# A change to a kernel

A Trainium2 kernel in Tile. Each change is traced through the code before it is run; then its result is given, and at the end why.

## The inputs

From the reference program:

~~~python
D_MODEL = 1024
BATCH = 1
SEQ = 1024
DEPTH = 2
GRID_W = 64
CTX_LEN = 256
HEAD_DIM = 64
NORM_EPS = 1e-6
ATT_HEADS = 4
ATT_KV_HEADS = 2
ATT_GROUP = ATT_HEADS // ATT_KV_HEADS
ATT_WIDTH = ATT_HEADS * HEAD_DIM
WINDOW = 128
ATT_BLOCK = 128
ROPE_BASE = 10000.0
SSD_HEADS = 6
SSD_HEAD_DIM = 64
SSD_GROUPS = 2
SSD_STATE = 128
SSD_CHUNK = 128
SSD_CONV_W = 5
SSD_D_INNER = SSD_HEADS * SSD_HEAD_DIM
SSD_CONV_CH = SSD_D_INNER + 2 * SSD_GROUPS * SSD_STATE
DN_HEADS = 6
DN_HEAD_K = 64
DN_HEAD_V = 64
DN_CHUNK = 64
DN_CONV_W = 5
DN_D_K = DN_HEADS * DN_HEAD_K
DN_D_V = DN_HEADS * DN_HEAD_V
DN_CONV_CH = 2 * DN_D_K + DN_D_V
D_MIX = ATT_WIDTH + SSD_D_INNER + DN_D_V
D_FF = 4 * D_MODEL
IN_SIZES = (ATT_WIDTH, ATT_KV_HEADS * HEAD_DIM, ATT_KV_HEADS * HEAD_DIM,
            SSD_CONV_CH, SSD_D_INNER, 2 * SSD_HEADS,
            DN_CONV_CH, DN_D_V, 2 * DN_HEADS, 2 * DN_HEADS)
D_IN = sum(IN_SIZES)
kernel_name = 'hymba_ssd_swa_gdn_prefix_dit'
~~~

The reference program's inputs, by name, type and shape:

~~~text
x: float32 [1, 1024, 1024]
c: float32 [1, 1024]
ctx: float32 [1, 256, 1024]
c_ctx: float32 [1024]
w_ada: float32 [2, 1024, 6144]
b_ada: float32 [2, 6144]
norm_g: float32 [2, 4, 1024]
w_in: float32 [2, 1024, 3364]
w_out: float32 [2, 1024, 1024]
attn_sink: float32 [2, 4]
ssd_conv_w: float32 [2, 896, 5]
ssd_conv_b: float32 [2, 896]
ssd_A_log: float32 [2, 2, 6]
ssd_dt_bias: float32 [2, 2, 6]
ssd_D: float32 [2, 6]
ssd_norm_g: float32 [2, 384]
dn_conv_w: float32 [2, 1152, 5]
dn_A_log: float32 [2, 2, 6]
dn_dt_bias: float32 [2, 2, 6]
dn_norm_g: float32 [2, 64]
w_mlp1: float32 [2, 1024, 4096]
w_mlp2: float32 [2, 4096, 1024]
~~~

## The kernel

This version passes the check below. Parts that the changes do not touch are left out, as marked.

~~~python
from contextlib import ExitStack
import numpy as np
import concourse.bass as bass
import concourse.tile as tile
from concourse import mybir
from concourse._compat import with_exitstack
F32 = mybir.dt.float32
F32R = mybir.dt.float32r
BF16 = mybir.dt.bfloat16
AF = mybir.ActivationFunctionType
ALU = mybir.AluOpType
AX = mybir.AxisListType
MULT, ADD, SUB, MAX = ALU.mult, ALU.add, ALU.subtract, ALU.max
# ... lines 14 to 16 left out
T = LT + LC
# ... lines 18 to 21 left out
NU = T // 128
# ... lines 23 to 26 left out
CN = ("ident", "ones", "uinc", "linc", "ustr", "lstr", "uinc64", "linc64", "perm", "tri", "ustr64", "lstr64", "pair", "neg", "amp", "amn")
NF = 10
UB = ((0, 1, 2, 9, 3), (8, 4, 7, 5, 6))
UPOS = {u: (b, i) for b, us in enumerate(UB) for i, u in enumerate(us)}
def _consts():
# ... lines 32 to 36 left out
    c["ones"] = (p >= 0) & (f >= 0)
# ... lines 38 to 43 left out
    c["pair"] = same
# ... lines 45 to 66 left out
        ps = row if d < 32 else col
# ... lines 68 to 72 left out
def _fm(w, cols):
    w = w[:, :, cols]
    n = w.shape[2] // 128
    return np.ascontiguousarray(w.reshape(DEPTH, KB, 128, n, 128).transpose(0, 3, 2, 1, 4))
def _rows(v):
    return np.broadcast_to(v.reshape(DEPTH, 1, -1), (DEPTH, 128, int(np.prod(v.shape[1:]))))
def _prep(i):
# ... lines 80 to 107 left out
    o["prm"] = np.concatenate([_rows(f[n]) for n in (
# ... lines 109 to 114 left out
def rfirst(c):
    return 3 - c if c < 4 else 23 - c
@with_exitstack
def kernel_body(ctx: ExitStack, tc: tile.TileContext, a: dict, out: bass.AP, dbg=None):
    nc = tc.nc
    V, S, G, P = nc.vector, nc.scalar, nc.gpsimd, nc.tensor
    PSUM = bass.MemoryType.PSUM
    dram = ctx.enter_context(tc.tile_pool(name="dram", bufs=1, space=bass.MemoryType.DRAM))
    cp = ctx.enter_context(tc.tile_pool(name="cp", bufs=1))
    mp = ctx.enter_context(tc.tile_pool(name="mp", bufs=1))
# ... lines 125 to 127 left out
    C = {n: cst[:, i] for i, n in enumerate(CN[:NF])}
    identb = cp.tile([128, 128], BF16, name="identb")
    V.tensor_copy(out=identb, in_=C["ident"])
    CB, CR = {}, {}
    with tc.tile_pool(name="cs0", bufs=1) as c0:
# ... lines 133 to 138 left out
    pair = CR["pair"].bitcast(F32)
# ... lines 140 to 145 left out
    S.activation(out=sc, in_=sc, func=AF.Silu)
    wp = ctx.enter_context(tc.tile_pool(name="wp", bufs=3))
# ... lines 148 to 152 left out
        S.copy(out=wh, in_=raw)
        eng.tensor_tensor(out=wl, in0=raw, in1=wh.bitcast(F32), op=SUB)
        return [w.rearrange("p (a b) -> p a b", b=128) for w in (wh, wl)]
    def proj(src, pss, xs, eng):
        for g in range(2):
            wh, wl = split_w(src[:, 4 * g:4 * g + 4].rearrange("p a b -> p (a b)"), eng)
            for ci, ps in pss.items():
                n = CHUNKS[ci][1]
                for k in range(4):
                    for j, (w_, x_) in enumerate(((wh, xs[ci][0]), (wh, xs[ci][1]), (wl, xs[ci][0]))):
                        P.matmul(out=ps[:, :n], lhsT=w_[:, k], rhs=x_[:, 4 * g + k, :n],
# ... lines 164 to 171 left out
        V.tensor_scalar(out=ngt, in0=ngt, scalar1=-1.0, scalar2=None, op0=MULT)
        mods[l] = [mod, bt, ngt, {}, {}]
    def ada(l, g, ap_, pp, sbp=None):
        mod, bt, ngt, s1s, ggs = mods[l]
        ps = pp.tile([128, 512], F32, tag="aps", name="aps")
        for r in range(2):
            for k in range(KB):
                w = ap_.tile([128, 4, 256], F32, tag="aw", name="aw")
                nc.sync.dma_start(out=w, in_=a["wada"][l, g, r, k])
                for q in range(4):
                    P.matmul(out=ps[32 * q:32 * q + 32, 256 * r:256 * r + 256], lhsT=sc[:, k], rhs=w[:, q],
                             start=(k == 0), stop=(k == KB - 1), tile_position=(0, 32 * q))
        sb = sbp.tile([128, 512], F32, tag="t2", name="asb", bufs=8) if sbp else ap_.tile([128, 512], F32, tag="asb", name="asb", bufs=1)
        S.copy(out=sb, in_=ps)
        pt = pp.tile([128, 512], F32, tag="aps", name="apt")
        for m in range(4):
            P.transpose(out=pt[:, m * 128:(m + 1) * 128], in_=sb[:, m * 128:(m + 1) * 128], identity=C["ident"])
        for m in range(4):
            V.tensor_tensor(
# ... lines 191 to 193 left out
                op=ADD)
        if g in (0, 2):
            w_ = g // 2
            s1 = mp.tile([128, KB, 2], F32, tag=f"s1{w_}{l}", name=f"s1{w_}{l}")
            sl = (8, 32)[w_]
            V.scalar_tensor_tensor(out=s1, in0=mod[:, sl:sl + 8], scalar=1.0,
                                   in1=ngt[:, 2 * w_].unsqueeze(2).to_broadcast([128, KB, 2]), op0=ADD, op1=MULT)
# ... lines 201 to 208 left out
    def nrsqrt(ps, n, scale, pool, tag, tag2, **kw):
        y = pool.tile([128, 512], F32, tag=tag, name=tag, **kw)
        S.activation(out=y[:, :n], in_=ps[:, :n], func=AF.Abs_reciprocal_sqrt, scale=scale, bias=epst)
        h = pool.tile([128, 512], F32, tag=tag2, name=tag2, **kw)
        S.activation(out=h[:, :n], in_=y[:, :n], func=AF.Square, scale=float(np.sqrt(0.5 * scale)))
        V.scalar_tensor_tensor(out=h[:, :n], in0=ps[:, :n], scalar=EPS / scale, in1=h[:, :n], op0=ADD, op1=MULT)
        V.scalar_tensor_tensor(out=y[:, :n], in0=h[:, :n], scalar=1.5, in1=y[:, :n], op0=SUB, op1=MULT)
        return y
    def rstd_of(src, n, pool, pp):
        accs = []
        for half in range(2):
# ... lines 220 to 222 left out
            for b in range(4 * half + 1, 4 * half + 4):
                sq = pool.tile([128, 512], F32, tag="t2", name="nsq", bufs=8)
                S.activation(out=sq[:, :n], in_=src(b), func=AF.Square)
                eng.tensor_tensor(out=acc[:, :n], in0=acc[:, :n], in1=sq[:, :n], op=ADD)
            accs.append(acc)
        ps = pp.tile([128, 512], F32, tag="nps", name="nps")
        for j, acc in enumerate(accs):
            P.matmul(out=ps[:, :n], lhsT=C["ones"], rhs=acc[:, :n], start=(j == 0), stop=(j == 1))
        return nrsqrt(ps, n, 1.0 / D, pool, "t2", "t2", bufs=8)
    def prenorm(l, w, h, ci, hi, lo, pool, pp):
# ... lines 233 to 235 left out
        r = rstd_of(lambda b: h[:, b, :n], n, pool, pp)
        for b in range(KB):
# ... lines 238 to 240 left out
            V.scalar_tensor_tensor(out=lo[:, b, :n], in0=q[:, :n], scalar=sh[:, b, c:c + 1],
                                   in1=hi[:, b, :n].bitcast(F32), op0=ADD, op1=SUB)
    def postnorm(l, w, y, ci, hsrc, pool, pp):
# ... lines 244 to 246 left out
        r = rstd_of(lambda b: y[:, b, :n], n, pool, pp)
        for b in range(KB):
# ... lines 249 to 252 left out
            G.tensor_tensor(out=y[:, b, :n], in0=q[:, :n], in1=ht[:, :n], op=ADD)
    def mixer_params(l):
        t = mp.tile([128, 58], F32, tag="prm", name="prm")
        nc.sync.dma_start(out=t, in_=a["prm"][l])
# ... lines 257 to 265 left out
        S.activation(out=ae, in_=t[:, 24:48], func=AF.Exp)
        sk8 = mp.tile([128, 4], F32, tag="sk8", name="sk8")
        V.tensor_scalar(out=sk8, in0=t[:, 48:52], scalar1=8.0, scalar2=None, op0=MULT)
        return dict(dtb=t[:, 0:24], ae=ae, sink=t[:, 48:52], sk8=sk8, Dp=t[:, 52:58], cw=cw, cb=cb, sg=sg, dg=dg)
    def gates(l, ap_, pool, prm):
        raw = ap_
        x = pool.tile([128, NU, 24], F32, name="gx")
        V.tensor_tensor(out=x, in0=raw[:, :, 0:24], in1=prm["dtb"].unsqueeze(1).to_broadcast([128, NU, 24]), op=ADD)
        e = pool.tile([128, NU, 24], F32, name="ge")
        S.activation(out=e, in_=x, func=AF.Abs)
        S.activation(out=e, in_=e, func=AF.Exp, scale=-1.0)
        z = pool.tile([128, NU, 24], F32, name="gz")
        V.tensor_scalar(out=z, in0=e, scalar1=2.0, scalar2=None, op0=ADD)
        V.reciprocal(out=z, in_=z)
        V.tensor_tensor(out=z, in0=z, in1=e, op=MULT)
        w = pool.tile([128, NU, 24], F32, name="gw")
        V.tensor_tensor(out=w, in0=z, in1=z, op=MULT)
        V.tensor_scalar(out=e, in0=w, scalar1=2.0 / 17, scalar2=None, op0=MULT)
        for k in (15, 13, 11, 9, 7, 5, 3):
            V.scalar_tensor_tensor(out=e, in0=e, scalar=2.0 / k, in1=w, op0=ADD, op1=MULT)
        V.scalar_tensor_tensor(out=e, in0=e, scalar=2.0, in1=z, op0=ADD, op1=MULT)
        sp = mp.tile([128, NU, 24], F32, tag="sp", name="sp")
        V.scalar_tensor_tensor(out=sp, in0=x, scalar=0.0, in1=e, op0=MAX, op1=ADD)
        ag = mp.tile([128, NU, 24], F32, tag="ag", name="ag")
        V.scalar_tensor_tensor(out=ag, in0=sp, scalar=-1.0, in1=prm["ae"].unsqueeze(1).to_broadcast([128, NU, 24]), op0=MULT, op1=MULT)
        beta = mp.tile([128, NU, 12], F32, tag="beta", name="beta")
        S.activation(out=beta, in_=raw[:, :, 24:36], func=AF.Sigmoid)
        return sp, ag, beta
    def in_proj(l, hl, prm, R, es):
        last = l == DEPTH - 1
        ip = es.enter_context(tc.tile_pool(name=f"ip{l}", bufs=2))
        i1 = es.enter_context(tc.tile_pool(name=f"i1{l}", bufs=1))
        pp = es.enter_context(tc.tile_pool(name=f"ipp{l}", bufs=4, space=PSUM))
# ... lines 299 to 304 left out
        def block(bi, ctxs=True):
            cis = [ci for ci in range(3) if ctxs or ci]
            pss = {ci: pp.tile([128, 512], F32, tag="ps", name="ps") for ci in cis}
            proj(a["winf"][l, bi], pss, hl, G)
            return [CHUNKS[ci] + (pss[ci],) for ci in cis]
        def conv(bi, ctxs=True):
# ... lines 311 to 316 left out
            w = prm["cw"]
            bias = prm["cb"][:, bi - 9:bi - 8] if bi >= 9 else 0.0
            S.activation(out=acc[:, lo:hi], in_=u[:, lo:hi], func=AF.Identity, scale=w[:, bi, 0:1], bias=bias)
            for k in range(1, 5):
                V.scalar_tensor_tensor(out=acc[:, lo:hi], in0=u[:, lo + k:hi + k], scalar=w[:, bi, k:k + 1], in1=acc[:, lo:hi], op0=MULT, op1=ADD)
# ... lines 322 to 326 left out
        def to_tm(s, dst):
            for u0 in (0, 4, 8):
                n = min(4, NU - u0)
                ps = Q["p"].tile([128, 4, 128], F32, tag="pq", name="pq")
                for j in range(n):
                    P.transpose(out=ps[:, j], in_=s[:, (u0 + j) * 128:(u0 + j + 1) * 128], identity=C["ident"])
                st = ip.tile([128, 4, 128], F32, tag="st", name="st", bufs=1)
                S.copy(out=st[:, :n], in_=ps[:, :n])
                nc.sync.dma_start(out=dst(u0, n), in_=st[:, :n])
        def l2n(s, scale, tp):
            for t0, n in CHUNKS:
# ... lines 338 to 340 left out
                P.matmul(out=ps[:, :n], lhsT=pair, rhs=sq[:, :n], start=True, stop=True)
                r = nrsqrt(ps, n, 1.0, tp, "lsq", "lsq", bufs=4)
                V.scalar_tensor_tensor(out=s[:, t0:t0 + n], in0=s[:, t0:t0 + n], scalar=-scale, in1=r[:, :n], op0=MULT, op1=MULT)
        gr = R["gdn"]
# ... lines 345 to 350 left out
        def tok_major(gi, units, evac, tp):
# ... lines 352 to 358 left out
            for u in units:
                ci = 0 if u < 2 else (1 if u < 6 else 2)
                o = u * 128 - CHUNKS[ci][0]
                ps = pp.tile([128, 512], F32, tag="ps", name="pst")
                n = 0
                for k in range(KB):
                    for x_, w_ in ((0, wh), (1, wh), (0, wl)):
                        P.matmul(out=ps[:, :274], lhsT=hl[ci][x_][:, k, o:o + 128], rhs=w_[:, k],
# ... lines 367 to 369 left out
        def put_z(u, ps, c0, c1, o, tp):
            z = tp.tile([128, 274], F32, tag="zt", name="zt", bufs=2)
            S.activation(out=z[:, :c1 - c0], in_=ps[:, c0:c1], func=AF.Silu)
            nc.sync.dma_start(out=R["ssd"][u, :, 1152 + o:1152 + o + c1 - c0], in_=z[:, :c1 - c0])
        def first(extra):
            with ExitStack() as e1:
                tp = e1.enter_context(tc.tile_pool(name=f"tm{l}", bufs=1))
                Q["p"] = e1.enter_context(tc.tile_pool(name=f"ipa{l}", bufs=3, space=PSUM))
# ... lines 378 to 386 left out
                nc.sync.dma_start(out=R["attv"], in_=vst)
                sp, ag, beta = gates(l, raw, tp, prm)
# ... lines 389 to 405 left out
            return sp, ag, beta
        def open_rest(es2):
            Q["p"] = es2.enter_context(tc.tile_pool(name=f"ipb{l}", bufs=1, space=PSUM))
        def rest():
            sr = R["ssd"]
            for j in range(3):
                s = conv(9 + j)
                to_tm(s, lambda u0, n, j=j: sr[u0:u0 + n, :, 128 * j:128 * j + 128].rearrange("u p f -> p u f"))
            for j in range(2):
                s = conv(12 + j)
                to_tm(s, lambda u0, n, j=j: sr[u0:u0 + n, :, 384 + 128 * j:512 + 128 * j].rearrange("u p f -> p u f"))
                nc.sync.dma_start(out=sr[:, :, 640 + 128 * j:768 + 128 * j].rearrange("u p f -> p u f"),
                                  in_=s.rearrange("p (u f) -> p u f", f=128))
            for j in range(2):
                s = conv(14 + j, ctxs=not last)
                u0 = 2 if last else 0
                nc.sync.dma_start(out=sr[u0:, :, 896 + 128 * j:1024 + 128 * j].rearrange("u p f -> p u f"),
                                  in_=s.rearrange("p (u f) -> p u f", f=128)[:, u0:])
            for j in range(3):
                ctxs = j == 2 or not last
                dst = ip.tile([128, T], F32, tag="sil", name="atq")
                for t0, n, ps in block(16 + j, ctxs=ctxs):
                    if t0 < LC:
                        S.copy(out=dst[:, t0:t0 + n], in_=ps[:, :n])
                        continue
                    rope = ip.tile([128, 2, 512], F32, tag="acc", name="rope", bufs=1)
                    nc.sync.dma_start(out=rope, in_=a["rope"][:, :, t0 - LC:t0 - LC + n])
                    x = ip.tile([128, 512], F32, tag="rx", name="rx", bufs=1)
                    S.copy(out=x, in_=ps)
                    rt = Q["p"].tile([128, 512], F32, tag="pq", name="rt")
                    P.matmul(out=rt, lhsT=C["perm"], rhs=x, start=True, stop=True)
                    y = ip.tile([128, 512], F32, tag="ry", name="ry", bufs=1)
                    V.tensor_tensor(out=y, in0=rt, in1=rope[:, 1], op=MULT)
                    G.tensor_tensor(out=x, in0=x, in1=rope[:, 0], op=MULT)
                    G.tensor_tensor(out=dst[:, t0:t0 + n], in0=x, in1=y, op=ADD)
                if j < 2:
                    u0 = 2 if last else 0
                    nc.sync.dma_start(out=R["attq"][u0:, :, j].rearrange("u p f -> p u f"),
# ... lines 444 to 461 stand in the diff
        V.tensor_copy(out=gh, in_=g)
        gl = gp1.tile([128, NU, 2, 6], F32, name="gl")
        V.tensor_tensor(out=gl, in0=g, in1=gh.bitcast(F32), op=SUB)
        def seg(mask, d):
            ps = pp.tile([128, 512], F32, tag="pp", name="seg")
            lt = C[mask] if mask in C else CR[mask].bitcast(F32)
            P.matmul(out=ps[:, :60], lhsT=lt, rhs=g[:, :, d], start=True, stop=True)
            return ps[:, :60].rearrange("p (u h) -> p u h", h=6)
        beg = gp1.tile([128, 2, NU, 6], F32, name="beg")
        edec = gp1.tile([128, 2, NU, 6], F32, name="edec")
        nbeta = gp1.tile([128, 2, 2, 32], F32, name="nbeta")
        egl = mp.tile([128, 2 * NU, 6], F32, tag="egl", name="egl")
        V.memset(nbeta, 0.0)
        for d in range(2):
            t = seg(("uinc64", "linc64")[d], d)
            S.activation(out=beg[:, d], in_=t, func=AF.Exp)
# ... lines 478 to 493 stand in the diff
        bc = lambda x: x.unsqueeze(2).to_broadcast([128, 6, 64])
        tri = C["tri"].rearrange("p (d i) -> p d i", d=2)
        neg = CB["neg"].rearrange("p (d i) -> p d i", d=2)
        def put(d, u, o, t):
# ... lines 498 to 505 stand in the diff
            kq = gp2.tile([128, 6, 2, 64], F32, tag="kq", name="kq")
            nc.sync.dma_start(out=kq, in_=R["gdn"][u][:, 0:768].rearrange("p (h k t) -> p h k t", h=6, k=2))
            kks = []
            for hh in range(2):
                ps = pp.tile([128, 512], F32, tag="pp", name="kk")
                kk = ps[:, :384].rearrange("p (h x) -> p h x", h=3)
                for h3 in range(3):
                    for c in range(2):
                        cs = slice(64 * c, 64 * c + 64)
                        P.matmul(out=kk[cs, h3], lhsT=kq[cs, 3 * hh + h3, 0], rhs=kq[cs, 3 * hh + h3].rearrange("p k t -> p (k t)"),
                                 start=True, stop=True)
                kks.append(kk)
            for d in range(2):
                am = []
                for x in (gh.bitcast(F32), gl):
                    t = gp2.tile([128, 6, 64], F32R, tag="am", name="am", bufs=2)
                    G.tensor_tensor(out=t, in0=bc(x[:, u, d]), in1=tri[:, d].unsqueeze(1).to_broadcast([128, 6, 64]), op=MULT)
                    am.append(t)
                ps = pp.tile([128, 512], F32, tag="pp", name="gD")
                Dm = ps[:, :384].rearrange("p (h i) -> p h i", h=6)
                P.matmul(out=Dm, lhsT=identb, rhs=neg[:, d].unsqueeze(1).to_broadcast([128, 6, 64]), start=True, stop=False)
                for j in range(2):
                    P.matmul(out=Dm, lhsT=CR[("lstr64", "ustr64")[d]], rhs=am[j], start=False, stop=(j == 1))
                E = gp2.tile([128, 6, 64], F32, tag="E", name="E")
                S.activation(out=E, in_=Dm, func=AF.Exp)
                L = Ls[d]
                st = None
                if not skip:
                    st = gp2.tile([128, 3, 6, 64], F32, tag="st3", name="st2")
                for hh in range(2):
# ... lines 536 to 538 left out
                if not skip:
                    ps = pp.tile([128, 512], F32, tag="pp", name="eg")
                    eg_ = ps[:, :384].rearrange("p (h i) -> p h i", h=6)
                    for j in range(2):
                        P.matmul(out=eg_, lhsT=CR["pair"], rhs=am[j], start=(j == 0), stop=(j == 1))
                    eg = gp2.tile([128, 6, 64], F32, tag="E", name="eg")
                    S.activation(out=eg, in_=eg_, func=AF.Exp)
                    V.tensor_tensor(out=st[:, 1], in0=kq[:, :, 1], in1=eg, op=MULT)
                    put(d, u, 1152, st[:, 0:2].rearrange("p a h i -> p (a h i)"))
        def invert(d, b, L):
            A = gp2.tile([128, 32, 32], F32, tag="Ai", name="Ai", bufs=1)
            X = gp2.tile([128, 32, 32], F32, tag="Xi", name="Xi", bufs=1)
            B = gp2.tile([128, 32], F32, tag="Bi", name="Bi")
            tmp = gp2.tile([128, 256], F32, tag="ti", name="ti", bufs=1)
            qa, qb = (0, 1) if d == 0 else (1, 0)
            ca, cb = slice(32 * qa, 32 * qa + 32), slice(32 * qb, 32 * qb + 32)
            sas = [slice(64 * c + 32 * qa, 64 * c + 32 * qa + 32) for c in range(2)]
            sbs = [slice(64 * c + 32 * qb, 64 * c + 32 * qb + 32) for c in range(2)]
# ... lines 557 to 563 left out
            for k in (range(1, 31) if d == 0 else range(30, 0, -1)):
                rows = slice(k + 1, 32) if d == 0 else slice(0, k)
                cols = slice(0, k) if d == 0 else slice(k + 1, 32)
# ... lines 567 to 570 left out
                V.tensor_tensor(out=X[:, rows, cols], in0=X[:, rows, cols], in1=tt, op=ADD)
# ... lines 572 to 575 left out
            Xr = gp2.tile([128, 32, 32], F32, tag="Ai", name="Xr", bufs=1)
            V.transpose(out=Xr.rearrange("p n j -> p j n"), in_=X.rearrange("p i j -> p j i"))
            Q = gp2.tile([128, 32, 32], F32, tag="Xi", name="Q", bufs=1)
            for n0 in (0, 15):
                ps = pp.tile([128, 512], F32, tag="pp", name="gQ")
                q_ = ps[:, :480].rearrange("p (n j) -> p n j", j=32)
                for n in range(15):
                    for c in range(2):
                        P.matmul(out=q_[sbs[c], n], lhsT=L[sas[c], n0 + n, cb], rhs=Xr[sas[c], n0 + n], start=True, stop=True,
                                 tile_position=(sas[c].start, sbs[c].start))
# ... lines 586 to 588 left out
            for n0 in (0, 15):
                ps = pp.tile([128, 512], F32, tag="pp", name="gT")
                q_ = ps[:, :480].rearrange("p (n j) -> p n j", j=32)
                for n in range(15):
                    for c in range(2):
                        P.matmul(out=q_[sas[c], n], lhsT=Q[sbs[c], n0 + n], rhs=L[sbs[c], n0 + n, cb], start=True, stop=True,
                                 tile_position=(sbs[c].start, sas[c].start))
# ... lines 596 to 598 left out
        def finish(u, Ts):
            r = gp2.tile([128, 768], F32, tag="kq", name="grec")
            nc.sync.dma_start(out=r, in_=R["gdn"][u][:, 768:1536])
# ... lines 602 to 604 left out
            for d in range(2):
                T_ = Ts[d]
                bek = gp2.tile([128, 6, 64], F32, tag="be", name="bek")
                G.tensor_tensor(out=bek, in0=ktm, in1=bc(beg[:, d, u]), op=MULT)
                bv = gp2.tile([128, 6, 64], F32, tag="be", name="bv")
                G.tensor_tensor(out=bv, in0=vtm, in1=bc(bt[:, u, d]), op=MULT)
                st = gp2.tile([128, 3, 6, 64], F32, tag="st3", name="st3")
                G.tensor_tensor(out=st[:, 2], in0=ktm, in1=bc(edec[:, d, u]), op=MULT)
                ps = pp.tile([128, 512], F32, tag="pp", name="wT")
                w = ps[:, :384].rearrange("p (h i) -> p h i", h=6)
                for h in range(6):
                    for c in range(2):
                        cs = slice(64 * c, 64 * c + 64)
                        P.matmul(out=w[cs, h], lhsT=bek[cs, h], rhs=T_[cs, n0 + h], start=True, stop=True)
                S.mul(out=st[:, 1], in_=w, mul=-1.0)
                ps = pp.tile([128, 512], F32, tag="pp", name="gu")
                w = ps[:, :384].rearrange("p (h i) -> p h i", h=6)
                for h in range(6):
                    for c in range(2):
                        cs = slice(64 * c, 64 * c + 64)
                        P.matmul(out=w[cs, h], lhsT=T_[cs, n0 + h], rhs=bv[cs, h], start=True, stop=True)
                S.copy(out=st[:, 0], in_=w)
                put(d, u, 0, st.rearrange("p a h i -> p (a h i)"))
        Ls = {}
        def prep_all(b):
            for d in range(2):
                t = gp2.tile([128, 32, 64], F32, tag="Lb", name="Lb", bufs=4)
                G.memset(t[:, 30:32], 0.0)
                Ls[d, b] = t
            for u in UB[b]:
                prep(u, (Ls[0, b], Ls[1, b]))
        prep_all(0)
        invert(0, 0, Ls[0, 0])
        prep_all(1)
        invert(1, 0, Ls[1, 0])
        for u in UB[0]:
            finish(u, (Ls[0, 0], Ls[1, 0]))
        for d in range(2):
            invert(d, 1, Ls[d, 1])
        for u in UB[1]:
            finish(u, (Ls[0, 1], Ls[1, 1]))
# ... lines 646 to 654 stand in the diff
            S.activation(out=sq, in_=oacc[:, u], func=AF.Square)
            ss = gp2.tile([128, 6], F32, tag="oss", name="oss")
            V.tensor_reduce(out=ss, in_=sq, axis=AX.X, op=ADD)
            G.tensor_scalar(out=ss, in0=ss, scalar1=1.0 / 64, scalar2=EPS, op0=MULT, op1=ADD)
            G.tensor_tensor(out=ss, in0=ss, in1=mhalf, op=ALU.pow)
            V.tensor_tensor(out=sq, in0=oacc[:, u], in1=ss.unsqueeze(2).to_broadcast([128, 6, 64]), op=MULT)
            z = gp2.tile([128, 3, 128], F32, tag="oz", name="oz")
            nc.sync.dma_start(out=z, in_=R["zg"][:, :, u * 128:u * 128 + 128].rearrange("j p t -> p j t"))
            ps = gpc.tile([128, 512], F32, tag="ops", name="on")
            for j in range(3):
# ... lines 665 to 670 stand in the diff
            cs_ = (s, rfirst(s))
            skip = last and s < 4
# ... lines 673 to 679 stand in the diff
                for cs in halves:
                    P.matmul(out=vp[cs, h], lhsT=r[cs, 1, h], rhs=St[cs, h], start=True, stop=True)
            vn = gp2.tile([128, 6, 64], F32, tag="vn", name="vn")
            V.tensor_tensor(out=vn, in0=vp, in1=r[:, 0], op=ADD)
            nS = None
# ... lines 685 to 700 stand in the diff
                for h in range(6):
                    for cs in halves:
                        P.matmul(out=op_[cs, h], lhsT=r[cs, 4, h], rhs=St[cs, h], start=True, stop=False)
# ... lines 704 to 714 stand in the diff
                    finish(u)
    def ssd(l, sp, ag, R, prm, es):
# ... lines 717 to 723 stand in the diff
        def seg(mask, d):
            ps = pp.tile([128, 512], F32, tag="pp", name="sseg")
            P.matmul(out=ps[:, :60], lhsT=C[mask], rhs=a4[:, :, d], start=True, stop=True)
            return ps[:, :60].rearrange("p (u h) -> p u h", h=6)
        ea = s1.tile([128, 2, NU, 6], F32, name="ea")
        wst = s1.tile([128, 2, NU, 6], F32, name="wst")
        dec = s1.tile([128, 2, NU, 6], F32, name="dec")
        for d in range(2):
            S.activation(out=ea[:, d], in_=seg(("uinc", "linc")[d], d), func=AF.Exp)
            S.activation(out=wst[:, d], in_=seg(("lstr", "ustr")[d], d), func=AF.Exp)
            V.tensor_tensor(out=wst[:, d], in0=wst[:, d], in1=dt[:, :, d], op=MULT)
            S.activation(out=dec[:, d], in_=seg("ones", d), func=AF.Exp)
        bc = lambda x: x.unsqueeze(2).to_broadcast([128, 6, 64])
        Hr = s1.tile([128, NU, 6, 64], F32, name="Hr")
        V.memset(Hr[:, 1], 0.0)
        def state(d, u, xt, btm):
            xw = s2.tile([128, 6, 64], F32, tag="xw", name="xw")
            G.tensor_tensor(out=xw, in0=xt, in1=bc(wst[:, d, u]), op=MULT)
            ps = pp.tile([128, 512], F32, tag="pp", name="sst")
            for g_ in range(2):
                P.matmul(out=ps[:, g_ * 192:g_ * 192 + 192], lhsT=btm[:, g_], rhs=xw[:, 3 * g_:3 * g_ + 3], start=True, stop=True)
            return ps[:, :384].rearrange("p (h v) -> p h v", h=6)
        for o, u in enumerate(REV[:-1]):
            nu = REV[o + 1]
            r = s2.tile([128, 640], F32, tag="sr", name="sr1")
            nc.sync.dma_start(out=r, in_=R["ssd"][u][:, 0:640])
            st = state(1, u, r[:, 0:384].rearrange("p (h v) -> p h v", h=6), r[:, 384:640].rearrange("p (g n) -> p g n", g=2))
            t = s2.tile([128, 6, 64], F32, tag="std", name="std")
            G.tensor_tensor(out=t, in0=Hr[:, u], in1=bc(dec[:, 1, u]), op=MULT)
            V.tensor_tensor(out=Hr[:, nu], in0=st, in1=t, op=ADD)
# ... lines 754 to 756 left out
        for u in range(NU):
# ... lines 758 to 760 left out
            nc.sync.dma_start(out=r[:, :nrec], in_=R["ssd"][u][:, 0:nrec])
            xt = r[:, 0:384].rearrange("p (h v) -> p h v", h=6)
            btm = r[:, 384:640].rearrange("p (g n) -> p g n", g=2)
            if not skip:
                bfm = r[:, 640:896].rearrange("p (g n) -> p g n", g=2)
                cfm = r[:, 896:1152].rearrange("p (g n) -> p g n", g=2)
                ps = pp.tile([128, 512], F32, tag="pp", name="sG")
                for g_ in range(2):
                    P.matmul(out=ps[:, g_ * 128:g_ * 128 + 128], lhsT=bfm[:, g_], rhs=cfm[:, g_], start=True, stop=True)
                Gm = []
                for mk in ("uinc", "linc"):
                    gm = s2.tile([128, 2, 128], F32, tag="gm" + mk, name="gm" + mk)
                    V.tensor_tensor(out=gm, in0=ps[:, :256].rearrange("p (g i) -> p g i", g=2),
                                    in1=C[mk].unsqueeze(1).to_broadcast([128, 2, 128]), op=MULT)
                    Gm.append(gm)
                ams = []
                for d, mk in ((0, "uinc"), (1, "linc")):
                    am = s2.tile([128, 6, 128], F32, tag="sam", name="sam")
                    G.tensor_tensor(out=am, in0=a4[:, u, d].unsqueeze(2).to_broadcast([128, 6, 128]),
                                    in1=C[mk].unsqueeze(1).to_broadcast([128, 6, 128]), op=MULT)
                    ams.append(am)
                E = s2.tile([128, 6, 128], F32, tag="sE", name="sE", bufs=1)
                for hh in range(2):
                    ps = pp.tile([128, 512], F32, tag="pp", name="sD")
                    P.matmul(out=ps[:, :384], lhsT=C["lstr"], rhs=ams[0][:, 3 * hh:3 * hh + 3], start=True, stop=False)
                    P.matmul(out=ps[:, :384], lhsT=C["ustr"], rhs=ams[1][:, 3 * hh:3 * hh + 3], start=False, stop=True)
                    S.activation(out=E[:, 3 * hh:3 * hh + 3], in_=ps[:, :384].rearrange("p (h i) -> p h i", h=3), func=AF.Exp)
                yps = pp.tile([128, 512], F32, tag="pp", name="sy")
# ... lines 789 to 797 left out
                for h in range(6):
                    for d in range(2):
                        P.matmul(out=yps[:, h * 64:h * 64 + 64], lhsT=M[d][:, h // 3, h % 3], rhs=xd[d][:, h], start=(d == 0), stop=(d == 1))
                y = s2.tile([128, 6, 64], F32, tag="sy", name="sy")
                G.tensor_tensor(out=y, in0=xt, in1=bc(prm["Dp"]), op=MULT)
                V.tensor_tensor(out=y, in0=y, in1=yps[:, :384].rearrange("p (h v) -> p h v", h=6), op=ADD)
                for d, H in ((0, Hf), (1, Hr[:, u])):
                    ps = pp.tile([128, 512], F32, tag="pp", name="sof")
                    for g_ in range(2):
                        P.matmul(out=ps[:, g_ * 192:g_ * 192 + 192], lhsT=cfm[:, g_], rhs=H[:, 3 * g_:3 * g_ + 3], start=True, stop=True)
                    yo = s2.tile([128, 6, 64], F32, tag="syo", name="syo")
                    V.tensor_tensor(out=yo, in0=ps[:, :384].rearrange("p (h v) -> p h v", h=6), in1=bc(ea[:, d, u]), op=MULT)
                    G.tensor_tensor(out=y, in0=y, in1=yo, op=ADD)
# ... lines 811 to 815 left out
                G.tensor_scalar(out=ssq[:, u], in0=ssq[:, u], scalar1=1.0 / 192, scalar2=EPS, op0=MULT, op1=ADD)
# ... lines 817 to 819 left out
                ps = pp.tile([128, 512], F32, tag="pp", name="syT")
                for j in range(3):
                    P.transpose(out=ps[:, j * 128:j * 128 + 128], in_=gy.rearrange("p g x -> p (g x)")[:, j * 128:j * 128 + 128], identity=C["ident"])
                m = s2.tile([128, 3, 128], F32, tag="smx", name="smx")
                V.tensor_tensor(out=m, in0=ps[:, :384].rearrange("p (j t) -> p j t", j=3), in1=prm["sg"].unsqueeze(2).to_broadcast([128, 3, 128]), op=MULT)
                nc.sync.dma_start(out=R["mix"][2:5, :, u * 128:u * 128 + 128].rearrange("j p t -> p j t"), in_=m)
            if u < NU - 1:
# ... lines 827 to 830 left out
                V.tensor_tensor(out=nH, in0=st, in1=t, op=ADD)
                Hf = nH
    def att(l, R, prm, es):
        last = l == DEPTH - 1
        a2 = es.enter_context(tc.tile_pool(name=f"at2{l}", bufs=2))
        pp = es.enter_context(tc.tile_pool(name=f"atp{l}", bufs=3, space=PSUM))
        a1 = es.enter_context(tc.tile_pool(name=f"at1{l}", bufs=1))
        kf = a1.tile([128, T], F32, name="attk")
        nc.sync.dma_start(out=kf, in_=R["attk"])
        vt = a1.tile([128, NU, 128], F32, name="attv")
        nc.sync.dma_start(out=vt, in_=R["attv"])
        for u in range(2 if last else 0, NU):
            q = a2.tile([128, 2, 128], F32, tag="aq", name="aq")
            nc.sync.dma_start(out=q, in_=R["attq"][u])
# ... lines 845 to 877 left out
            for h in range(4):
                gq, ga = h // 2, h % 2
                hs = slice(64 * gq, 64 * gq + 64)
                pss = []
                for b in range(nb):
                    ps = pp.tile([128, 512], F32, tag="pp", name="asc")
# ... lines 884 to 886 left out
                    for x in todo:
                        if x[0] == "s":
                            _, _, c0, s0, n = x
                            P.matmul(out=ps[:, c0:c0 + n], lhsT=q[hs, ga], rhs=kf[hs, s0:s0 + n], start=(c0 == 0),
                                     stop=not any(y[0] == "m" for y in todo), skip_group_check=True)
                        else:
                            _, _, c0, nm, o0, n = x
                            P.matmul(out=ps[:, c0:c0 + n], lhsT=identb, rhs=CB[nm][:, o0:o0 + n], start=False, stop=True, skip_group_check=True)
# ... lines 895 to 897 left out
                V.tensor_scalar(out=nm4[:, h:h + 1], in0=mx[:, h, 0:1], scalar1=prm["sk8"][:, h:h + 1], scalar2=-0.125, op0=MAX, op1=MULT)
                for b in range(nb):
                    S.activation(out=Pm[:, h, b * cb:(b + 1) * cb], in_=pss[b][:, :cb], func=AF.Exp, scale=0.125, bias=nm4[:, h:h + 1],
                                 accum_out=sm[:, h, b:b + 1])
            V.tensor_tensor(out=es4, in0=prm["sink"], in1=nm4, op=ADD)
            S.activation(out=es4, in_=es4, func=AF.Exp)
            for b in range(nb):
                V.tensor_tensor(out=es4, in0=es4, in1=sm[:, :, b], op=ADD)
            V.reciprocal(out=es4, in_=es4)
            ops = pp.tile([128, 512], F32, tag="pp", name="aop")
            nkb = nk // 128
            for h in range(4):
                PT = a2.tile([128, 5, 128], F32, tag="aPT", name="aPT", bufs=1)
                for s0 in range(0, nkb, 4):
                    n = min(4, nkb - s0)
                    ps = pp.tile([128, 512], F32, tag="pp", name="apT")
                    for j in range(n):
                        P.transpose(out=ps[:, j * 128:j * 128 + 128], in_=Pm[:, h, (s0 + j) * 128:(s0 + j) * 128 + 128], identity=C["ident"])
                    S.copy(out=PT[:, s0:s0 + n], in_=ps[:, :n * 128].rearrange("p (s q) -> p s q", q=128))
                for j in range(nkb):
                    P.matmul(out=ops[:, h * 64:h * 64 + 64], lhsT=PT[:, j], rhs=vt[:, vts[j], 64 * (h // 2):64 * (h // 2) + 64],
# ... lines 919 to 921 left out
            ps = pp.tile([128, 512], F32, tag="pp", name="aoT")
            for j in range(2):
                P.transpose(out=ps[:, j * 128:j * 128 + 128], in_=o.rearrange("p h d -> p (h d)")[:, j * 128:j * 128 + 128], identity=C["ident"])
            m = a2.tile([128, 2, 128], F32, tag="amix", name="amix")
            S.copy(out=m, in_=ps[:, :256].rearrange("p (j t) -> p j t", j=2))
            nc.sync.dma_start(out=R["mix"][0:2, :, u * 128:u * 128 + 128].rearrange("j p t -> p j t"), in_=m)
# ... lines 928 to 932 left out
    R = []
    for l in range(DEPTH):
        R.append(dict(
            gdn=dram.tile([NU, 128, 1536], F32, name=f"rg{l}"),
            step=dram.tile([2 * NU, 128, 1920], F32, name=f"rt{l}"),
            ssd=dram.tile([NU, 128, 1536], F32, name=f"rs{l}"),
            attq=dram.tile([NU, 128, 2, 128], F32, name=f"rq{l}"),
            attk=dram.tile([128, T], F32, name=f"rk{l}"),
            attv=dram.tile([128, NU, 128], F32, name=f"rv{l}"),
            zg=dram.tile([3, 128, T], F32, name=f"rz{l}"),
            mix=dram.tile([KB, 128, T], F32, name=f"rm{l}")))
    HL = {}
    def hilo(ci):
        n = CHUNKS[ci][1]
        return [HL["p"].tile([128, KB, n], F32R, tag=f"t{n}", name=f"t{x}{n}", bufs=4 if n == 512 else 2) for x in "hl"]
    hls = ExitStack()
    HL["p"] = hls.enter_context(tc.tile_pool(name="hl0", bufs=1))
    for l in range(DEPTH):
        ada_init(l)
    ahl = {}
    with tc.tile_pool(name="n0", bufs=2) as npool, tc.tile_pool(name="n0p", bufs=2, space=PSUM) as npp, \
            tc.tile_pool(name="adaw", bufs=5) as ap_, tc.tile_pool(name="adap", bufs=2, space=PSUM) as app:
        hs = {}
        for ci, (t0, n) in enumerate(CHUNKS):
            if ci == 2:
                ada(0, 0, ap_, app)
            h = npool.tile([128, KB, n], F32, tag=f"h{n}", name="h0", bufs=n // 256)
            nc.sync.dma_start(out=h, in_=a["hT"][:, :, t0:t0 + n].rearrange("k p t -> p k t"))
            hs[ci] = h
        for ci in range(3):
            ahl[ci] = hilo(ci)
            prenorm(0, 0, hs[ci], ci, ahl[ci][0], ahl[ci][1], npool, npp)
    for l in range(DEPTH):
# ... lines 966 to 986 stand in the diff
                    nc.sync.dma_start(out=dbg[f"{k}{l}"][:, :, 256 * l:], in_=r[k][:, :, 256 * l:])
        hls = ExitStack()
        HL["p"] = hls.enter_context(tc.tile_pool(name=f"hl{l + 1}", bufs=1))
        mhl = {}
        passes = [[1], [2]] if last else [[0, 1], [2]]
        with ExitStack() as es:
            hp = es.enter_context(tc.tile_pool(name=f"mh{l}", bufs=5))
            rp = es.enter_context(tc.tile_pool(name=f"mr{l}", bufs=2))
            yp = es.enter_context(tc.tile_pool(name=f"my{l}", bufs=1))
            pp = es.enter_context(tc.tile_pool(name=f"mpx{l}", bufs=3, space=PSUM))
            py = es.enter_context(tc.tile_pool(name=f"mpy{l}", bufs=3, space=PSUM))
            npp = es.enter_context(tc.tile_pool(name=f"mnp{l}", bufs=1, space=PSUM))
            def new_y(ci):
                n = CHUNKS[ci][1]
                return yp.tile([128, KB, n], F32, tag=f"y{n}", name="y", bufs=n // 256)
            def load_mix(ci):
                t0, n = CHUNKS[ci]
                mh = hilo(ci)
                for k in (2, 3, 4, 5, 6, 7, 0, 1):
                    t = rp.tile([128, 512], F32, tag="t2", name="mxr", bufs=8)
                    nc.sync.dma_start(out=t[:, :n], in_=r["mix"][k, :, t0:t0 + n])
                    S.copy(out=mh[0][:, k], in_=t[:, :n])
                    V.tensor_tensor(out=mh[1][:, k], in0=t[:, :n], in1=mh[0][:, k].bitcast(F32), op=SUB)
                return mh
            mx = {ci: load_mix(ci) for ci in passes[0]}
            for pi, ps_ in enumerate(passes):
                ys = {ci: new_y(ci) for ci in ps_}
                for m in range(KB):
                    pss = {ci: pp.tile([128, 512], F32, tag="pu", name="po") for ci in ps_}
                    proj(a["wout"][l, m], pss, mx, V)
                    for ci in ps_:
# ... lines 1018 to 1027 left out
            if not last:
                ap_ = es.enter_context(tc.tile_pool(name=f"adawm{l}", bufs=2))
                app = es.enter_context(tc.tile_pool(name=f"adapm{l}", bufs=1, space=PSUM))
            for pi, ps_ in enumerate(passes):
                ys = {ci: new_y(ci) for ci in ps_}
                hid = {}
                def up(blk):
                    pss = {ci: pp.tile([128, 512], F32, tag="pu", name="pu") for ci in ps_}
# ... lines 1036 to 1047 left out
                def down(g):
                    for m in range(KB):
                        wh, wl = split_w(a["w2"][l, g, m].rearrange("p k f -> p (k f)"), V)
                        for ci in ps_:
# ... lines 1052 to 1054 left out
                            for k in range(4):
                                hh, hl = hid[4 * g + k, ci]
                                for w_, x_ in ((wh, hh), (wh, hl), (wl, hh)):
                                    P.matmul(out=ps[:, :n], lhsT=w_[:, k], rhs=x_, start=(i == 0), stop=(i == 11))
# ... lines 1059 to 1061 left out
                            else:
                                V.tensor_tensor(out=ys[ci][:, m], in0=ps[:, :n], in1=ys[ci][:, m], op=ADD)
# ... lines 1064 to 1073 left out
                for ci in ps_:
# ... lines 1075 to 1078 left out
                    else:
                        nc.sync.dma_start(out=hd[l + 1][:, :, t0:t0 + n].rearrange("k p t -> p k t"), in_=ys[ci])
                        ahl[ci] = hilo(ci)
                        prenorm(l + 1, 0, ys[ci], ci, ahl[ci][0], ahl[ci][1], rp, npp)
    hls.close()
# ... lines 1084 to 1086 left out
def kernel(**inputs):
# ... lines 1088 to 1091 left out
    for name, v in _prep(inputs).items():
        arrays[f"in_{name}_dram"] = v
        aps[name] = nc.dram_tensor(f"in_{name}_dram", v.shape, mybir.dt.from_np(v.dtype), kind="ExternalInput").ap()
# ... lines 1095 to 1099 left out
~~~

## The check

Each version is built for the chip and then run in the instruction-level simulator with its race detector on. The run must end, and the outputs must be finite and agree with the reference within bounds. A version can fail by a data race, a semaphore race, a deadlock, NaN or inf, wrong values, a read of memory that it has not written, or a refusal by the build. The simulator fills memory that was never written with NaN and refuses most reads of bytes that still belong to an earlier tile. Tile gives a tile its slot at its first write; tiles of one tag take their slots in the order in which the code first writes them, while other ready work may be reordered; a deadlock over slots is found when the kernel is built.

## Change 1, to the kernel above

~~~diff
--- before.py
+++ after.py
@@ -444,18 +444,19 @@
                                       in_=dst.rearrange("p (u f) -> p u f", f=128)[:, u0:])
                 else:
                     nc.sync.dma_start(out=R["attk"], in_=dst)
+        def gate_z():
             for j in range(3):
                 s = ip.tile([128, T], F32, tag="sil", name="zg")
                 for t0, n, ps in block(19 + j, ctxs=not last):
                     S.activation(out=s[:, t0:t0 + n], in_=ps[:, :n], func=AF.Silu)
                 t0 = LC if last else 0
                 nc.sync.dma_start(out=R["zg"][j, :, t0:], in_=s[:, t0:])
-        return first, open_rest, rest
+        return first, open_rest, rest, gate_z
     def gdn_local(l, ag, beta, R, es):
         last = l == DEPTH - 1
-        gp1 = es.enter_context(tc.tile_pool(name=f"gp1{l}", bufs=1))
-        gp2 = es.enter_context(tc.tile_pool(name=f"gp2{l}", bufs=2))
-        pp = es.enter_context(tc.tile_pool(name=f"gpp{l}", bufs=3, space=PSUM))
+        gp1 = es.enter_context(tc.tile_pool(name=f"gp1{l}", bufs=1, side="right"))
+        gp2 = es.enter_context(tc.tile_pool(name=f"gp2{l}", bufs=2, side="right"))
+        pp = es.enter_context(tc.tile_pool(name=f"gpp{l}", bufs=3, space=PSUM, side="right"))
         g = ag.rearrange("p u (w d h) -> p u w d h", w=2, d=2)[:, :, 1]
         bt = beta.rearrange("p u (d h) -> p u d h", d=2)
         gh = gp1.tile([128, NU, 2, 6], F32R, name="gh")
@@ -478,16 +479,18 @@
             V.tensor_tensor(out=beg[:, d], in0=beg[:, d], in1=bt[:, :, d], op=MULT)
             t = seg(("lstr64", "ustr64")[d], d)
             S.activation(out=edec[:, d], in_=t, func=AF.Exp)
-            t = seg("pair", d)
-            et = gp1.tile([128, NU, 6], F32, tag="et", name="et")
-            S.activation(out=et, in_=t, func=AF.Exp)
+            hs = slice(64 * d, 64 * d + 64)
             for hf in range(2):
-                sl = slice(64 * hf, 64 * hf + 64)
+                ps = pp.tile([128, 512], F32, tag="pp", name="seg")
+                P.matmul(out=ps[:, :60], lhsT=C["ones"][64 * hf:64 * hf + 64], rhs=g[64 * hf:64 * hf + 64, :, d], start=True, stop=True)
+                t = ps[hs, :60].rearrange("p (u h) -> p u h", h=6)
                 if d == 0:
-                    V.tensor_copy(out=egl[sl, hf:2 * NU:2], in_=et[sl])
+                    S.activation(out=egl[hs, hf:2 * NU:2], in_=t, func=AF.Exp)
                 else:
+                    et = gp1.tile([128, NU, 6], F32, tag="et", name="et")
+                    S.activation(out=et[hs], in_=t, func=AF.Exp)
                     for u in range(NU):
-                        V.tensor_copy(out=egl[sl, rfirst(2 * u + hf)], in_=et[sl, u])
+                        V.tensor_copy(out=egl[hs, rfirst(2 * u + hf)], in_=et[hs, u])
             for u in range(NU):
                 b, i = UPOS[u]
                 V.tensor_scalar(out=nbeta[:, d, b, i * 6:i * 6 + 6], in0=bt[:, u, d], scalar1=-1.0, scalar2=None, op0=MULT)
@@ -498,8 +501,7 @@
             for c in range(2):
                 ch = 2 * u + c
                 s_ = ch if d == 0 else rfirst(ch)
-                cs = slice(64 * c, 64 * c + 64)
-                nc.sync.dma_start(out=R["step"][s_, cs, o:o + t.shape[1]], in_=t[cs])
+                nc.sync.dma_start(out=R["step"][s_, 64 * d:64 * d + 64, o:o + t.shape[1]], in_=t[64 * c:64 * c + 64])
         def prep(u, Ls):
             skip = last and u < 2
             i = UPOS[u][1]
@@ -646,9 +648,9 @@
         return egl
     def gdn_scan(l, egl, R, prm, es):
         last = l == DEPTH - 1
-        gp1 = es.enter_context(tc.tile_pool(name=f"gc1{l}", bufs=1))
-        gp2 = es.enter_context(tc.tile_pool(name=f"gc2{l}", bufs=2))
-        gpc = es.enter_context(tc.tile_pool(name=f"gpc{l}", bufs=1, space=PSUM))
+        gp1 = es.enter_context(tc.tile_pool(name=f"gc1{l}", bufs=1, side="right"))
+        gp2 = es.enter_context(tc.tile_pool(name=f"gc2{l}", bufs=2, side="right"))
+        gpc = es.enter_context(tc.tile_pool(name=f"gpc{l}", bufs=1, space=PSUM, side="right"))
         oacc = gp1.tile([128, NU, 6, 64], F32, name="oacc")
         def finish(u):
             sq = gp2.tile([128, 6, 64], F32, tag="osq", name="osq")
@@ -665,6 +667,7 @@
                 P.transpose(out=ps[:, j * 128:j * 128 + 128], in_=sq.rearrange("p h v -> p (h v)")[:, j * 128:j * 128 + 128], identity=C["ident"])
             V.scalar_tensor_tensor(out=z, in0=ps[:, :384].rearrange("p (j t) -> p j t", j=3), scalar=prm["dg"][:, 0:1], in1=z, op0=MULT, op1=MULT)
             nc.sync.dma_start(out=R["mix"][5:8, :, u * 128:u * 128 + 128].rearrange("j p t -> p j t"), in_=z)
+        halves = (slice(0, 64), slice(64, 128))
         St = gp2.tile([128, 6, 64], F32, tag="St", name="St", bufs=3)
         V.memset(St, 0.0)
         for s in range(2 * NU):
@@ -673,7 +676,6 @@
             nr = 3 if skip else 5
             r = gp2.tile([128, 5, 6, 64], F32, tag="stp", name="stp", bufs=3)
             nc.sync.dma_start(out=r[:, :nr], in_=R["step"][s][:, :nr * 384].rearrange("p (a h i) -> p a h i", a=nr, h=6))
-            halves = [slice(64 * (ch % 2), 64 * (ch % 2) + 64) for ch in cs_]
             vps = gpc.tile([128, 512], F32, tag="vps", name="vps")
             vp = vps[:, :384].rearrange("p (h v) -> p h v", h=6)
             for h in range(6):
@@ -685,16 +687,13 @@
             if s < 2 * NU - 1:
                 sd = gp2.tile([128, 6, 64], F32, tag="sd", name="sd")
                 G.tensor_tensor(out=sd, in0=St, in1=egl[:, s].unsqueeze(2).to_broadcast([128, 6, 64]), op=MULT)
-                sps = gpc.tile([128, 512], F32, tag="sps", name="sps")
+                sps = gpc.tile([128, 512], F32, tag="vps", name="sps")
                 sp_ = sps[:, :384].rearrange("p (h v) -> p h v", h=6)
                 for h in range(6):
                     for cs in halves:
-                        P.matmul(out=sp_[64 - cs.start:128 - cs.start, h], lhsT=r[cs, 2, h], rhs=vn[cs, h], start=True, stop=True,
-                                 tile_position=(cs.start, 64 - cs.start))
+                        P.matmul(out=sp_[cs, h], lhsT=r[cs, 2, h], rhs=vn[cs, h], start=True, stop=True)
                 nS = gp2.tile([128, 6, 64], F32, tag="St", name="St", bufs=3)
-                for cs in halves:
-                    ns = slice(64 - cs.start, 128 - cs.start)
-                    V.tensor_tensor(out=nS[ns], in0=sp_[ns], in1=sd[cs], op=ADD)
+                V.tensor_tensor(out=nS, in0=sp_, in1=sd, op=ADD)
             if not skip:
                 ops = gpc.tile([128, 512], F32, tag="ops", name="ops")
                 op_ = ops[:, :384].rearrange("p (h v) -> p h v", h=6)
@@ -704,11 +703,12 @@
                     for cs in halves:
                         P.matmul(out=op_[cs, h], lhsT=r[cs, 3, h], rhs=vn[cs, h], start=False, stop=True)
                 for d, (ch, cs) in enumerate(zip(cs_, halves)):
-                    dst = oacc[cs, ch // 2]
+                    q = 64 * (ch % 2)
+                    dst = oacc[q:q + 64, ch // 2]
                     if (ch < rfirst(ch)) == (d == 0):
                         S.copy(out=dst, in_=op_[cs])
                     else:
-                        V.tensor_tensor(out=dst, in0=dst, in1=op_[cs], op=ADD)
+                        V.tensor_tensor(out=dst, in0=op_[cs], in1=dst, op=ADD)
             St = nS
             for u in range(2 if last else 0, NU):
                 if max(2 * u + 1, rfirst(2 * u), rfirst(2 * u + 1)) == s:
@@ -717,7 +717,7 @@
         last = l == DEPTH - 1
         s1 = es.enter_context(tc.tile_pool(name=f"sd1{l}", bufs=1))
         s2 = es.enter_context(tc.tile_pool(name=f"sd2{l}", bufs=2))
-        pp = es.enter_context(tc.tile_pool(name=f"spp{l}", bufs=2, space=PSUM))
+        pp = es.enter_context(tc.tile_pool(name=f"spp{l}", bufs=3, space=PSUM))
         aw = ag[:, :, 0:12]
         dt = sp[:, :, 0:12].rearrange("p u (d h) -> p u d h", d=2)
         a4 = aw.rearrange("p u (d h) -> p u d h", d=2)
@@ -966,21 +966,25 @@
         last = l == DEPTH - 1
         r = R[l]
         prm = mixer_params(l)
+        es_scan = ExitStack()
         with ExitStack() as e2:
-            first, open_rest, rest = in_proj(l, ahl, prm, r, e2)
+            first, open_rest, rest, gate_z = in_proj(l, ahl, prm, r, e2)
             def extra(es_):
                 ap_ = es_.enter_context(tc.tile_pool(name=f"adaw{l}", bufs=3))
                 app = es_.enter_context(tc.tile_pool(name=f"adap{l}", bufs=1, space=PSUM))
                 return lambda g_: ada(l, g_, ap_, app)
             sp, ag, beta = first(extra)
             open_rest(e2)
-            egl = gdn_local(l, ag, beta, r, e2)
-            rest()
+            with ExitStack() as e3:
+                egl = gdn_local(l, ag, beta, r, e3)
+                rest()
+            gdn_scan(l, egl, r, prm, es_scan)
+            gate_z()
         hls.close()
         with ExitStack() as e2:
-            gdn_scan(l, egl, r, prm, e2)
             ssd(l, sp, ag, r, prm, e2)
             att(l, r, prm, e2)
+        es_scan.close()
         if dbg is not None:
             for k in ("mix",):
                 if f"{k}{l}" in dbg:
~~~

### Trace

1. Hunks in the diff's order.
 - `in_proj`: the three z-gate blocks leave `rest` and become `gate_z`, which writes `R["zg"]` through tag `sil`.
 - `gdn_local` pools: `side="right"`, counts unchanged.
 - `egl`: the `pair` segment sum becomes two K=64 matmuls with `C["ones"]`. Rows are now picked by direction d.
 - `put`: the destination rows of `R["step"]` become `64*d`, and the source stays `t[64*c:...]`.
 - `gdn_scan` pools: `side="right"`.
 - Scan body: `halves` is fixed, `sps` moves to tag `vps`, the state update is one add over 128 rows, and `dst` of `oacc` goes by `q = 64 * (ch % 2)`.
 - `ssd`: PSUM pool from 2 to 3 buffers.
 - Main loop: `gdn_local` and `rest` in `e3`, then `gdn_scan` on `es_scan`, then `gate_z()`, then `ssd` and `att`.

2. Step records. Does the scan meet direction d on rows 64d? Take u=0. With d=0, chunks 0 and 1 go to steps 0 and 1, rows 0-63. With d=1, `rfirst(0)=3` and `rfirst(1)=2`, so steps 3 and 2 get rows 64-127. Middle, u=5: chunks 10 and 11 go to steps 10 and 11 for d=0, and to 13 and 12 for d=1. Last, u=9: chunks 18 and 19 go to steps 18 and 19, and to 5 and 4. Each of the 20 steps receives both halves. For the skipped u<2 in the last layer, only steps 0-3 lack columns 1152 on, and there `nr = 3` reads 1152 columns. The records match.

3. `egl`. For hf=1 the operands are `C["ones"][64:128]` and `g[64:128, :, d]`, both starting at partition 64, K=64, 60 output columns, all 128 output partitions. Every output row therefore holds the sum over that chunk. `t = ps[hs, :60]` takes rows 0-63 for d=0 and 64-127 for d=1. d=0 fills steps 0,2,...,18 and 1,3,...,19. d=1 fills `rfirst(2*u+hf)`, a permutation of 0..19. `et[hs]` writes the same rows that the copies read. `ones` is at index 1 in `CN`, inside the first NF=10, so `C` has it. All of `egl` is written before `sd` reads it.

4. Scan state. Old code swapped halves because the rows went by `ch % 2`, which flips from one step to the next in both directions. With d fixed to a half, `vp[cs]`, `sp_[cs]` and `op_[cs]` all contract and emit on the same half, and `sd` carries the same rows. The add `nS = sp_ + sd` has equal starts. The recurrence agrees with the previous one, relabelled.

5. Sharing tag `vps` with one buffer: can slots lock? Order of first writes is vps(s), sps(s), vps(s+1). vps(s) is last read by the `vn` add, whose result feeds the sps matmuls. sps(s) is last read by the `nS` add, whose result the next vps matmuls need anyway. No cycle. Each tile has its own `start=True` single matmuls, so no accumulation crosses them.

6. `oacc`. At s=0: d=0 has ch=0, q=0. d=1 has ch=3, q=64, reading `op_[64:128]`. At s=1: d=0 has ch=1, q=64, reading `op_[0:64]`, a shift by two quadrants. The add has one input in PSUM and one in SBUF, so the Trainium skill's VectorE hazard, which needs two SBUF tensor inputs in different quadrants, does not apply. At most one input is in PSUM, as the PSUM page requires. First-touch test: s=1, ch=1, `rfirst(1)=2`, so d=0 copies; chunk 2 is also copied on d=1. At s=2, d=0 meets ch=2, with 2<1 false, so it adds. Sound.

7. PSUM banks. `ipp` 4 + `ipb` 1 + `gpp` 3 = 8. Once `e3` closes: 4 + 1 + 2 (tags `vps`, `ops`) = 7. In the later block: `gpc` 2 + `spp` 3 + `atp` 3 = 8. The MLP pools open after `es_scan.close()`. It fits.

8. SBUF during `gate_z`. Scan pools: `oacc` 15,360 B, `stp` 23,040, `St` 4,608, and `osq`, `oz`, `vn`, `sd` at 3,072 each, about 55 KB. The `gdn_local` pools they follow hold `Lb` 32,768, `st3` 9,216, `Ai` and `Xi` 8,192, `kq` 6,144 and more, already above that. The later block holds the same pools as before. Space is not the concern.

9. The moved block: who writes `R["zg"]` before its first read? The only writer printed is `nc.sync.dma_start(out=R["zg"][j, :, t0:], in_=s[:, t0:])`, now in `gate_z`. The reader is in the scan's `finish`: `nc.sync.dma_start(out=z, in_=R["zg"][:, :, u * 128:u * 128 + 128]...)`. Is `finish` deferred until after `gate_z`? The loop in `gdn_scan` calls it directly: `if max(2 * u + 1, rfirst(2 * u), rfirst(2 * u + 1)) == s:` then `finish(u)`. For u=0 that is max(1,3,2)=3, so it is called at s=3 of layer 0. For u=5 it is max(11,13,12)=13. For u=9 it is max(19,5,4)=19. All ten calls are traced inside `gdn_scan(l, egl, r, prm, es_scan)`.

10. Can the scheduler still put the writes first? Dependencies are drawn from the order of tracing. The calls stand as `gdn_scan(...)` and then `gate_z()`, so each read of `zg` precedes each write and the pair is a write-after-read: the writes wait for the reads. Formerly `rest()`, holding the writes, ran before `gdn_scan`. `zg` is a separate tile per layer (`name=f"rz{l}"`, one buffer), so no earlier layer supplies bytes. At layer 0, `finish(0)` reads `zg[:, :, 0:128]`, which nothing has written. The read is certain on every schedule.

11. What follows: z would enter `in1=z` of the multiply and go to `R["mix"][5:8]`, spreading NaN if the run continued. The read itself comes first. Whether the build or the simulator reports it, the cause is a tile read before its first write.

12. Forecast: layout, banks and slots hold, but moving the z gate behind the scan leaves ten reads of `R["zg"]` per layer ahead of their writer. The version is expected to fail by a read of memory never written, with NaN as the downstream form.

Verdict before the run: it reads memory that it has not written, or goes out of bounds (chance of passing: 4 in 100).

### Result

The version produced NaN or inf.

~~~text
NonfiniteError: rz0_104 has 49152 nan elements, 100%
~~~

## Trying a fix

Steps 9 and 10 found this fault. `rz0` is layer 0's `zg`, and 49152 is 3 × 128 × 128, the slice one `finish` call loads, wholly unwritten. Tracing `gate_z()` before `gdn_scan` makes every such load wait for its writer.

~~~diff
--- before.py
+++ after.py
@@ -979,6 +979,6 @@
                 egl = gdn_local(l, ag, beta, r, e3)
                 rest()
+            gate_z()
             gdn_scan(l, egl, r, prm, es_scan)
-            gate_z()
         hls.close()
         with ExitStack() as e2:
~~~

The loads of `zg` now depend on its stores; in the last layer both start at token 256. The scan keeps its place beside `in_proj`'s pools, with 4 + 1 + 2 PSUM banks, and the later 2 + 3 + 3 are unchanged. `gate_z` waits for nothing from the scan, so no cycle arises. The remaining risk is a fault hidden behind the NaN, in the relabelled state or `egl`, but the steps on those hold. Chance of passing: 90 in 100.

The patched version passed the check.

The run confirms that the NaN is gone and that no second fault lay behind it in the simulator; the patched version was not run on a chip. The patch cures the fault. It gives up some overlap: `finish` holds the one `ops` buffer until its z load lands, so the output matmuls of the steps after s=3 in layer 0, and after s=13 in the last, wait for all three gate blocks. The state update takes no `ops` buffer and can run ahead only while its other buffers last. Deferring the `finish` calls past `gate_z()` would also do.

## Why change 1 failed

Tile draws its dependencies from the order of tracing, as step 10 says. A load traced before the store it needs becomes the first half of a write after a read, and nothing makes it wait for data. Before the change, `rest()` held the stores and was traced ahead of `gdn_scan`. On a chip the fault would give wrong values: the load takes whatever the DRAM tile held, and `finish` multiplies it into `R["mix"][5:8]`.

The trace in hindsight. The forecast was right about the cause, though the failure was reported as NaN and not as a read of unwritten memory. Steps 9 and 10 decided it. Step 12 is off in "ten reads of `R["zg"]` per layer": `range(2 if last else 0, NU)` gives ten in layer 0 and eight in the last layer. Step 11 left open who reports it; the message shows the simulator finding NaN in the `zg` data itself. The pass of the patched version, with the same scan, `egl` and pool lines, supports steps 2 to 8 in the simulator. Step 9 rests on the printed writers, with some lines of `in_proj` left out; the pass fits it.

To carry over. When a producer is split out of a function and called later, check that its call is still traced before every read that needs its data: Tile orders accesses to the same bytes by the order of tracing and will not move a write ahead of an earlier-traced read of them.
